# A change to a kernel

A Trainium2 kernel in Tile. Each change is traced through the code before it is run; then its result is given, and at the end why.

## The inputs

From the reference program:

~~~python
D_MODEL = 2048
BATCH = 1
SEQ = 256
DEPTH = 1
D_MIX = D_MODEL
ATTN_WIDTH = D_MIX // 2
SSM_WIDTH = D_MIX - ATTN_WIDTH
DIFF_HEAD_DIM = 64
N_DIFF_HEADS = ATTN_WIDTH // (2 * DIFF_HEAD_DIM)
SSM_GROUP = 16
N_SSM_GROUPS = SSM_WIDTH // SSM_GROUP
SSM_STATE = 64
D_FF = ((8 * D_MODEL) // 3 + 255) // 256 * 256
Q_BLOCK = 128
DT_MIN = 1e-3
DT_MAX = 1e-1
LN_EPS = 1e-5
RMS_EPS = 1e-5
DEEPNORM_ALPHA = (2 * DEPTH) ** 0.25
DEEPNORM_BETA = (8 * DEPTH) ** -0.25
FFN_RES_WEIGHT = 0.5
N_SUBLAYERS = 3
IN_COLS = 3 * ATTN_WIDTH + SSM_WIDTH
kernel_name = 'hymba_style_diffattn_s5_macaron_deepnorm_adaln'
~~~

The reference program's inputs, by name, type and shape:

~~~text
x: float32 [1, 256, 2048]
c: float32 [1, 2048]
w_cond: float32 [1, 2048, 18432]
b_cond: float32 [1, 18432]
ffn1_w1: float32 [1, 2048, 5632]
ffn1_w3: float32 [1, 2048, 5632]
ffn1_w2: float32 [1, 5632, 2048]
w_in: float32 [1, 2048, 4096]
lambda_q1: float32 [1, 64]
lambda_k1: float32 [1, 64]
lambda_q2: float32 [1, 64]
lambda_k2: float32 [1, 64]
subln_g: float32 [1, 128]
ssm_a_re: float32 [1, 64, 64]
ssm_a_im: float32 [1, 64, 64]
ssm_log_dt: float32 [1, 64]
ssm_b_re: float32 [1, 64, 64, 16]
ssm_b_im: float32 [1, 64, 64, 16]
ssm_c_re: float32 [1, 64, 16, 64]
ssm_c_im: float32 [1, 64, 16, 64]
ssm_d: float32 [1, 1024]
glu_w: float32 [1, 1024, 1024]
glu_b: float32 [1, 1024]
w_out: float32 [1, 2048, 2048]
ffn2_w1: float32 [1, 2048, 5632]
ffn2_w3: float32 [1, 2048, 5632]
ffn2_w2: float32 [1, 5632, 2048]
ln_g: float32 [1, 3, 2048]
ln_b: float32 [1, 3, 2048]
~~~

## The kernel

This version passes the check below. Parts that the changes do not touch are left out, as marked.

~~~python
import math
from contextlib import ExitStack
import numpy as np
import concourse.bass as bass
import concourse.tile as tile
from concourse import mybir
from concourse.masks import make_identity
F32 = mybir.dt.float32
F32R = mybir.dt.float32r
I32 = mybir.dt.int32
AF = mybir.ActivationFunctionType
ALU = mybir.AluOpType
AX = mybir.AxisListType
D = 2048
T = 256
F = 5632
NK = D // 128
NF = F // 128
ALPHA = 2.0 ** 0.25
EPS = 1e-5
LAMBDA_INIT = 0.8 - 0.6 * math.exp(0.0)
PIECES = ((0, 16), (16, 16), (32, 12))
# ... lines 23 to 35 stand in the diff
    def __init__(self, engine):
        self.engine, self.ops = engine, []
    def __getattr__(self, name):
        def call(out, *a, **k):
            n = 1
            for d in out.shape[1:]:
                n *= d
            self.ops.append((0.07 + n / 960.0, lambda: getattr(self.engine, name)(out, *a, **k)))
        return call
    def take(self):
        ops, self.ops = self.ops, []
        return ops
class Job:
    def __init__(self, mm, src, post=None):
        self.mm, self.src = mm, src
        self.pre, self.post = [], [post] if post else []
def tile_layer(tc, A, out):
    nc = tc.nc
    V, S, PE, SP, GP = nc.vector, nc.scalar, nc.tensor, nc.sync, nc.gpsimd
    with ExitStack() as ctx:
        sb = ctx.enter_context(tc.tile_pool(name="sb", bufs=1))
        ring = ctx.enter_context(tc.tile_pool(name="ring", bufs=2))
        tmp = ctx.enter_context(tc.tile_pool(name="tmp", bufs=2))
        dram = ctx.enter_context(tc.tile_pool(name="dram", bufs=1, space=bass.MemoryType.DRAM))
        psp = ctx.enter_context(tc.tile_pool(name="psp", bufs=8, space=bass.MemoryType.PSUM))
        ctx.enter_context(tc.manual_schedule())
        def psum():
            return psp.tile([128, 512], F32, tag="ps", name="ps")
        def slab(name, dt=F32):
            return sb.tile([128, D], dt, tag="slab", name=name, bufs=NSLAB)
        def small(shape, name, bufs=2, dt=F32, tag=None):
# ... lines 67 to 71 left out
        def cells(t):
            n = [0]
            def take(name=None, w=NG, dt=F32):
                n[0] += 1
                v = t[:, (n[0] - 1) * NG:(n[0] - 1) * NG + w]
                return v.bitcast(dt) if dt != F32 else v
            return take
        ident = sb.tile([128, 128], F32, tag="ident", name="ident")
        make_identity(nc, ident)
        ones = sb.tile([128, 128], F32, tag="ones", name="ones")
        V.memset(ones, 1.0)
        mask = sb.tile([128, 384], F32, tag="mask", name="mask")
        GP.memset(mask, 0.0)
        for c0 in (0, 256):
            GP.affine_select(out=mask[:, c0:c0 + 128], in_=mask[:, c0:c0 + 128], compare_op=ALU.is_ge, fill=NEG,
                             base=0, pattern=[[-1, 128]], channel_multiplier=1)
        shapes = dict(cT=(NK,), bcT=(9, NK), lngT=(3, NK), lnbT=(3, NK), s5a=(3, NG), s5d=(8,), glub=(8,), sublng=(1,))
# ... lines 89 to 96 left out
        cT, bcT, lngT, lnbT, s5a, s5d, glub, sublng = (view[k] for k in shapes)
        lamv = w1([128, 4, 64], "lamv")
        SP.dma_start(lamv, A["lamv"].rearrange("(o a) b -> o a b", o=1).to_broadcast([128, 4, 64]))
        sc = sb.tile([128, NK], F32, tag="sc", name="sc")
        S.activation(sc, cT, AF.Silu)
        modT = sb.tile([128, 9, NK], F32, tag="modT", name="modT")
        lam = sb.tile([128, 1], F32, tag="lam", name="lam")
        growD = dram.tile([2, D], F32, tag="growD", name="growD")
        scrA = dram.tile([8, 128, 1536], F32, tag="scrA", name="scrA")
        scrB = dram.tile([8, 128, D], F32, tag="scrB", name="scrB")
# ... lines 107 to 126 stand in the diff
        def gv_step(n):
            def go():
# ... lines 129 to 138 stand in the diff
                    V.scalar_tensor_tensor(out=a, in0=t, scalar=sc[:, kt:kt + 1], in1=a, op0=ALU.mult, op1=ALU.add)
                gv_load(n + GVB)
            return go
        phase = ExitStack()
        ctx.enter_context(phase)
# ... lines 144 to 185 stand in the diff
            V.tensor_scalar(k, xc, 1.4426950408889634, MAGIC, op0=ALU.mult, op1=ALU.add)
            V.tensor_scalar(k, k, MAGIC, None, op0=ALU.subtract)
            V.scalar_tensor_tensor(r, in0=k, scalar=-0.693359375, in1=xc, op0=ALU.mult, op1=ALU.add)
            V.scalar_tensor_tensor(r, in0=k, scalar=2.12194440e-4, in1=r, op0=ALU.mult, op1=ALU.add)
            V.tensor_scalar(p, r, 1.0 / 5040.0, None, op0=ALU.mult)
            for c in (720.0, 120.0, 24.0, 6.0, 2.0, 1.0):
# ... lines 192 to 194 left out
            qi = take(w=n, dt=I32)
            V.tensor_copy(qi, q)
            V.scalar_tensor_tensor(o, in0=p, scalar=1.0, in1=qi.bitcast(F32), op0=ALU.add, op1=ALU.mult)
        def vsincos(V, so, co, x, take):
            k, r, z, a, b, s, c, e = (take() for _ in range(8))
# ... lines 200 to 228 left out
        def cmul(V, ore, oim, ar, ai, br, bi, t1, t2, conj_im=False):
# ... lines 230 to 238 left out
        def s5_prep():
            E = Later(V)
            p2 = cells(st["gv"].tile([128, 38 * NG], F32, tag="cells", name="cells", bufs=1))
            are, aim, ldt = s5a[:, 0, :], s5a[:, 1, :], s5a[:, 2, :]
            dt, mag, cs, sn, lr, li, kr, ki, u, v, r4, c4, s4, q1, q2, q3, q4 = (p2() for _ in range(17))
# ... lines 244 to 248 left out
            vsincos(E, sn, cs, u, p2)
            E.tensor_tensor(lr, mag, cs, op=ALU.mult)
# ... lines 251 to 266 left out
            cmul(E, q3, q4, cs, sn, cs, sn, q1, q2)
            cmul(E, c4, s4, q3, q4, q3, q4, q1, q2)
            first = E.take()
            def wide(x, g0, g, n):
                return x[:, g0:g0 + g].unsqueeze(2).to_broadcast([128, g, n])
            def begin():
                W["a"], W["b"], W["f"] = slab("s5w"), slab("s5w"), [slab("s5f"), slab("s5f")]
# ... lines 274 to 276 left out
                GP.memset(W["b"][:, 0:1024], 0.0)
                for x in W["f"]:
                    GP.memset(x[:, 0:1280], 0.0)
                GP.dma_start(scrA[:, :, 1024:1536].rearrange("b p x -> p b x"),
                             W["b"][:, 0:512].unsqueeze(1).to_broadcast([128, 8, 512]))
                W["dI"] = W["f"][0][:, 1280:1536].rearrange("p (b x) -> p b x", b=8)
                for g in range(4):
                    sl = slice(32 * g, 32 * g + 32)
# ... lines 285 to 288 left out
            def quarter(q):
                def load():
                    GP.dma_start(W["f"][1][:, 1280:1792].rearrange("p (k x) -> p k x", k=4),
                                 A["s5bc"][:, :, q * 128:(q + 1) * 128])
                return load
            def quarter_ops(q):
                g0 = 8 * q
                def go():
                    B = [v3(W["f"][1][:, 1280:1792], i) for i in range(4)]
                    t = [v3(W["f"][0][:, 1536:1920], i) for i in range(3)]
                    w = [[v3(W["a"], 4 * r + j) for j in range(4)] for r in range(2)]
                    c = [[v3(W["a"], 8 + 4 * r + j) for j in range(4)] for r in range(2)]
                    W["c0"] = (B[2], t[2])
                    lrb, lib = wide(lr, g0, 8, 16), wide(li, g0, 8, 16)
                    cmul(E, w[0][3], w[1][3], wide(kr, g0, 8, 16), wide(ki, g0, 8, 16), B[0], B[1], t[0], t[1])
                    E.tensor_scalar(t[2], B[3], -1.0, None, op0=ALU.mult)
                    for i in range(4):
                        if i < 3:
# ... lines 307 to 313 stand in the diff
                    X = W["X"][b % 2].rearrange("p (r g j e h) -> p r g j e h", r=2, g=4, j=4, e=2)
                    Fv = W["f"][b % 2][:, 0:1280].rearrange("p (r g k e h) -> p r g k e h", r=2, g=4, k=5, e=2)
                    gs = slice(4 * (b % 2), 4 * (b % 2) + 4)
                    for e in range(2):
                        ps_ = slice(e * 64, e * 64 + 64)
                        for r in range(2):
                            src = W["a"][ps_, r * 512:(r + 1) * 512].rearrange("p (j g h) -> p g j h", j=4, h=16)
                            S.copy(X[ps_, r, :, :, e, :], src[:, gs])
                            src = W["a"][ps_, 1024 + r * 512:1024 + (r + 1) * 512].rearrange("p (j g h) -> p g j h",
                                                                                            j=4, h=16)
                            S.copy(Fv[ps_, r, :, 1:5, e, :], src[:, gs])
                            S.copy(Fv[ps_, r, :, 0, e, :], W["c0"][r][ps_, gs, :])
                return go
            def mats(b):
                def go():
                    X, Fb, est = W["X"][b % 2], W["f"][b % 2], W["est"]
                    for r in range(2):
                        p = psum()
                        for g in range(4):
                            PE.transpose(p[:, g * 128:(g + 1) * 128], X[:, (r * 4 + g) * 128:(r * 4 + g + 1) * 128],
                                         ident)
                        S.copy(est[:, r * 512:(r + 1) * 512], p)
                    GP.dma_start(scrA[b, :, 0:1024], est)
                    GP.dma_start(scrB[b, :, 0:1280], Fb[:, 0:1280])
                    pk = psum()
                    for g in range(4):
                        for r in range(2):
                            PE.matmul(pk[32 * g:32 * g + 32, 0:128],
                                      X[:, (r * 4 + g) * 128 + 96:(r * 4 + g) * 128 + 128],
                                      Fb[:, (r * 4 + g) * 160:(r * 4 + g) * 160 + 128],
                                      start=r == 0, stop=r == 1, tile_position=(0, 32 * g))
                    ks = small([128, 128], "ks", 2)
                    S.copy(ks, pk[:, 0:128])
                    GP.tensor_tensor(ks[:, 0:32], ks[:, 0:32], W["dI"][:, b, :], op=ALU.add)
                    GP.dma_start(KD[b], ks)
                    for j in range(4):
                        n = 128 - 32 * j
                        GP.dma_start(
                            scrA[b, 32 * j:32 * j + 32, 1024:1536].rearrange("p (g x) -> p g x", g=4)[:, :, 32 * j:128],
                            KD[b].rearrange("(g p) x -> p g x", g=4)[:, :, 0:n])
                return go
            def tables(hf):
                g0 = 16 * hf
                def go():
                    if hf == 0:
                        for k in ("a", "b", "f", "X", "est", "dI", "c0"):
                            W.pop(k)
                        W["cs"], W["rt"] = slab("tabc"), slab("tabr")
                    x = W["cs"].rearrange("p (r g c) -> p r g c", r=2, c=64)
# ... lines 363 to 377 left out
                            E.tensor_copy(q2, q4)
                    def store():
                        d = scrB[4 * hf:4 * hf + 4, :, 1280:2048].rearrange("b p (r x) -> p b r x", r=3)
                        for r in range(3):
                            src = W["cs"][:, r * 1024:(r + 1) * 1024] if r < 2 else W["rt"][:, 0:1024]
# ... lines 383 to 389 stand in the diff
            rest = [(1.0, begin), (0.1, quarter(0)), wait(5.0)]
            for q in range(4):
                rest += [(0.0, quarter_ops(q)), wait(1.0)]
                for b in (2 * q, 2 * q + 1):
                    rest += [(0.1, pads(b)), wait(4.0), (0.1, mats(b)), wait(1.5)]
                if q < 3:
                    rest += [(0.1, quarter(q + 1)), wait(4.0)]
            rest += [(0.0, tables(0)), (0.0, tables(1))]
            return first, rest
# ... lines 399 to 402 left out
            V.tensor_reduce(sm, pr, axis=AX.X, op=ALU.add)
            vexp(V, ex, sm, cells(w1([128, 256], "lamc")), 2)
            V.tensor_tensor(lam, ex[:, 0:1], ex[:, 1:2], op=ALU.subtract)
            V.tensor_scalar(lam, lam, LAMBDA_INIT, None, op0=ALU.add)
        class Stream:
# ... lines 408 to 424 stand in the diff
                    lo = ring.tile([128, CH], F32R, tag="lo", name="lo", bufs=AHEAD)
                    S.copy(hi, raw)
                    V.tensor_tensor(lo, raw, hi.bitcast(F32), op=ALU.subtract)
                    self.parts[self.sp] = (hi, lo)
                    self.sp += 1
                    self.load_to(self.sp + RAW)
            def run(self, n):
                for _ in range(n):
                    j = self.q[self.done]
                    for f in j.pre:
                        f()
                    j.mm(*self.parts.pop(self.done))
                    for f in j.post:
# ... lines 438 to 444 stand in the diff
        def kx(tiles, k, t0=0, t1=T):
            return tiles[k // 8][:, (k % 8) * T + t0:(k % 8) * T + t1]
        def put(hi, lo, src, scale, bias):
            f = w1([128, T], "uf")
            S.activation(f, src, AF.Identity, scale=scale, bias=bias)
            V.tensor_copy(hi, f)
            V.tensor_tensor(lo, f, hi.bitcast(F32), op=ALU.subtract)
        def form_a(p, hi, lo, UH, UL, k0, first, last):
            for k in range(8):
                w = hi[:, k * 128:(k + 1) * 128]
                PE.matmul(p, w, kx(UH, k0 + k), start=first and k == 0, stop=False)
                PE.matmul(p, w, kx(UL, k0 + k), start=False, stop=False)
            for k in range(8):
                PE.matmul(p, lo[:, k * 128:(k + 1) * 128], kx(UH, k0 + k), start=False, stop=last and k == 7)
        def form_b(pd, hi, lo, AH, AL, k0, first, last):
            for i in range(2):
                w = hi[:, i * 512:(i + 1) * 512]
                for t in range(2):
                    PE.matmul(pd[t], kx(AH, k0 + i, t * 128, t * 128 + 128), w, start=first and i == 0, stop=False)
                    PE.matmul(pd[t], kx(AL, k0 + i, t * 128, t * 128 + 128), w, start=False, stop=False)
            for i in range(2):
                for t in range(2):
                    PE.matmul(pd[t], kx(AH, k0 + i, t * 128, t * 128 + 128), lo[:, i * 512:(i + 1) * 512],
# ... lines 468 to 478 left out
        def residual(t, db, p):
            cs = slice(db * 512, (db + 1) * 512)
            Y = st["Y"][t]
            r = w2([128, 512], "r")
            V.tensor_tensor(r, p, st["G"][:, cs], op=ALU.mult)
            V.tensor_tensor(Y[:, cs], r, Y[:, cs], op=ALU.add)
            V.bn_stats(st["st"][t][:, db, :], Y[:, cs])
        def ln(sub):
            Y, sts, nxt = st["Y"], st["st"], sub + 1
            for t in range(2):
# ... lines 489 to 493 left out
                for q in range(4):
                    cs = slice(q * 512, (q + 1) * 512)
                    V.tensor_scalar(Y[t][:, cs], Y[t][:, cs], mv[:, 0:1], rs, op0=ALU.subtract, op1=ALU.mult)
            if sub < 2:
                gs, bt = small([128, NK], "gs"), small([128, NK], "bt")
                V.tensor_tensor(gs, lngT[:, sub, :], modT[:, nxt * 3 + 1, :], op=ALU.mult)
                V.tensor_tensor(bt, lnbT[:, sub, :], modT[:, nxt * 3 + 1, :], op=ALU.mult)
                V.tensor_tensor(bt, bt, modT[:, nxt * 3, :], op=ALU.add)
                st["U"] = pairs("U")
                for k2 in range(NK // 2):
                    p = psum()
                    for i in range(2):
                        for t in range(2):
                            PE.transpose(p[:, i * 256 + t * 128:i * 256 + (t + 1) * 128],
# ... lines 508 to 512 left out
            gb, bb = slab("gb"), slab("bb")
            SP.dma_start(gb, A["lng"][sub:sub + 1, :].to_broadcast([128, D]))
            SP.dma_start(bb, A["lnb"][sub:sub + 1, :].to_broadcast([128, D]))
            if sub == 2:
                for t in range(2):
                    for q in range(2):
                        cs = slice(q * 1024, (q + 1) * 1024)
                        V.tensor_tensor(Y[t][:, cs], Y[t][:, cs], gb[:, cs], op=ALU.mult)
                        V.tensor_tensor(Y[t][:, cs], Y[t][:, cs], bb[:, cs], op=ALU.add)
                        SP.dma_start(out[t * 128:(t + 1) * 128, cs], Y[t][:, cs])
                return
            X = st["X"]
            for t in range(2):
                bg.append((2.2, lambda t=t: V.tensor_tensor(X[t], Y[t], gb, op=ALU.mult)))
                bg.append((2.2, lambda t=t: V.tensor_tensor(X[t], X[t], bb, op=ALU.add)))
        def new_stats():
            st["st"] = [small([128, 4, 6], f"st{t}", 1) for t in range(2)]
        def ffn(w13, w2, nko=0):
            jobs = []
            B = {}
            def mk_ko(q, f):
                def mm(hi, lo):
                    if q == 0:
                        B["ko", f] = psum()
                    for m in range(2):
                        p = B["ko", f][:, m * 256:(m + 1) * 256]
                        for k in range(4):
                            w = hi[:, m * 512 + k * 128:m * 512 + (k + 1) * 128]
                            PE.matmul(p, w, kx(st["U"][0], 4 * q + k), start=q == 0 and k == 0 and m == 0, stop=False,
                                      skip_group_check=True)
                            PE.matmul(p, w, kx(st["U"][1], 4 * q + k), start=False, stop=False, skip_group_check=True)
                    for m in range(2):
                        p = B["ko", f][:, m * 256:(m + 1) * 256]
                        for k in range(4):
                            PE.matmul(p, lo[:, m * 512 + k * 128:m * 512 + (k + 1) * 128], kx(st["U"][0], 4 * q + k),
                                      start=False, stop=q == 3 and k == 3, skip_group_check=True)
                def post():
                    up_post(B.pop(("ko", f)), f)
                return Job(mm, w13[f, :, :, q * 512:(q + 1) * 512].rearrange("m p x -> p m x"),
                           post if q == 3 else None)
# ... lines 553 to 561 left out
            def mk_up(ft, m, h, slot):
                def mm(hi, lo):
                    if m == 0 and h == 0:
                        B["ps"] = psum()
                    form_a(B["ps"][:, m * 256:(m + 1) * 256], hi, lo, *st["U"], 8 * h, h == 0, h == 1)
                def post():
                    up_post(B["ps"], slot)
                return Job(mm, halves(w13[ft, m], h), post if m and h else None)
            def mk_down(pi, db, c, nch, f):
                def mm(hi, lo):
                    if c == 0:
                        B["pd"] = [psum(), psum()]
                    form_b(B["pd"], hi, lo, *st["H"], c * 2, c == 0, c == nch - 1)
                def post():
                    cs = slice(db * 512, (db + 1) * 512)
                    if pi == 0 and db == 0:
                        st["Y"] = [slab("Y"), slab("Y")]
                    for t in range(2):
                        p, y = B["pd"][t], st["Y"][t][:, cs]
# ... lines 581 to 586 left out
                return Job(mm, halves(w2[db, f // 4], f // 2 % 2), post if c == nch - 1 else None)
            def z(t):
                def go():
                    Y, X = st["Y"][t], st["X"][t]
                    V.tensor_tensor(Y, Y, st["G"], op=ALU.mult)
                    V.scalar_tensor_tensor(out=Y, in0=X, scalar=ALPHA, in1=Y, op0=ALU.mult, op1=ALU.add)
                return go
            for q in range(4):
                for f in range(nko):
                    jobs.append(mk_ko(q, f))
            for pi, (f0, nf) in enumerate(PIECES):
                for s in range(nko if pi == 0 else 0, nf):
                    for m in range(2):
                        for h in range(2):
                            jobs.append(mk_up(f0 + s, m, h, s))
                    if pi == 2 and s in (4, 6):
                        jobs[-1].post.append(z(s // 2 - 2))
                for db in range(4):
                    for c in range(nf // 2):
                        jobs.append(mk_down(pi, db, c, nf // 2, f0 + 2 * c))
            return jobs
        def mixer():
            jobs = []
            M = {}
            def mk_s(t, hf):
                def mm(hi, lo):
                    if hf == 0:
                        M["ps"] = psum()
                    form_a(M["ps"][:, 0:256], hi, lo, *st["U"], 8 * hf, hf == 0, hf == 1)
                def post():
                    s = w1([128, 4, 64], "sT")
                    S.copy(s, M["ps"][:, 0:256].rearrange("p (c i) -> p i c", i=4))
                    GP.dma_start(sD[t * 128:(t + 1) * 128], s)
                    if t % 4 == 3:
                        h = t // 4
                        if h == 0:
                            M["U4"] = slab("U4")
                        for i in range(4):
                            GP.dma_start(
# ... lines 626 to 628 left out
                return Job(mm, halves(A["win_a"][t], hf), post if hf else None)
            def mk_qk(h, which, hf):
                def mm(hi, lo):
                    if hf == 0:
                        M["ps"] = psum()
                    form_a(M["ps"][:, 0:256], hi, lo, *st["U"], 8 * hf, hf == 0, hf == 1)
                def post():
                    if h == 0:
                        M[which] = slab(which)
                    S.copy(M[which][:, h * T:(h + 1) * T], M["ps"][:, 0:256])
                return Job(mm, halves(A["win_a"][8 + 2 * h + (which == "k")], hf), post if hf else None)
            def mk_v(db, c):
                def mm(hi, lo):
                    if c == 0:
                        M["pd"] = [psum(), psum()]
                    form_b(M["pd"], hi, lo, *st["U"], c * 2, c == 0, c == 7)
                def post():
# ... lines 646 to 650 left out
            def s5_load(b):
                def go():
                    e, m = slab("s5e"), st["gv"].tile([128, D], F32, tag="s5m", name="s5m")
                    GP.dma_start(e[:, 0:1536], scrA[b])
                    GP.dma_start(m, scrB[b])
                    M["b", b] = (e, m)
                return go
            def s5_in(b):
                def go():
                    e, m = M["b", b]
                    cs, sn, r4 = (m[:, 1280 + 256 * i:1536 + 256 * i] for i in range(3))
                    p = psum()
                    for r in range(2):
                        for g in range(4):
                            PE.matmul(p[:, r * 256 + g * 64:r * 256 + (g + 1) * 64],
                                      e[:, r * 512 + g * 128:r * 512 + (g + 1) * 128],
                                      M["U4"][:, (4 * b + g) * 64:(4 * b + g + 1) * 64], start=True, stop=True)
                    a, c = w2([128, 2, 256], "sa"), w2([128, 2, 256], "sb")
                    bc = cs.unsqueeze(1).to_broadcast([128, 2, 256])
                    bs = sn.unsqueeze(1).to_broadcast([128, 2, 256])
                    pv = p.rearrange("p (r x) -> p r x", r=2)
                    V.tensor_tensor(a, pv, bc, op=ALU.mult)
                    V.tensor_tensor(c, pv, bs, op=ALU.mult)
                    V.tensor_tensor(a[:, 0, :], a[:, 0, :], c[:, 1, :], op=ALU.add)
                    V.tensor_tensor(a[:, 1, :], a[:, 1, :], c[:, 0, :], op=ALU.subtract)
                    for r in range(2):
                        V.tensor_tensor_scan(c[:, r, :], r4, a[:, r, :], 0.0, op0=ALU.mult, op1=ALU.add)
                    d = w2([128, 2, 256], "sd")
                    V.tensor_tensor(a, c, bc, op=ALU.mult)
                    V.tensor_tensor(d, c, bs, op=ALU.mult)
                    h = e[:, 1536:2048].rearrange("p (r g c) -> p r g c", r=2, g=4)
                    GP.memset(h[:, :, :, 0:1], 0.0)
                    V.tensor_tensor(h[:, 0, :, 1:64], a[:, 0, :].rearrange("p (g c) -> p g c", c=64)[:, :, 0:63],
                                    d[:, 1, :].rearrange("p (g c) -> p g c", c=64)[:, :, 0:63], op=ALU.subtract)
                    V.tensor_tensor(h[:, 1, :, 1:64], a[:, 1, :].rearrange("p (g c) -> p g c", c=64)[:, :, 0:63],
                                    d[:, 0, :].rearrange("p (g c) -> p g c", c=64)[:, :, 0:63], op=ALU.add)
                    M["h", b] = h
                return go
            def s5_out(b):
                def go():
                    e, m = M.pop(("b", b))
                    h = M.pop(("h", b))
                    p = psum()
                    for g in range(4):
                        o = p[:, g * 64:(g + 1) * 64]
                        PE.matmul(o, e[:, 1024 + g * 128:1024 + (g + 1) * 128], M["U4"][:, (4 * b + g) * 64:(4 * b + g + 1) * 64],
                                  start=True, stop=False)
                        for r in range(2):
                            PE.matmul(o, m[:, r * 640 + g * 160 + 32:r * 640 + (g + 1) * 160],
                                      h[:, r, g, 0:64], start=False, stop=r == 1)
                    y = w1([128, 4, 64], "y4")
                    S.copy(y, p[:, 0:256].rearrange("p (g c) -> p g c", c=64))
                    for i in range(4):
                        GP.dma_start(yD[b * 128:(b + 1) * 128, i, :].rearrange("(g p) c -> p g c", p=32),
                                     y[32 * i:32 * i + 32])
                return go
            def s5_gelu():
                yt, M["g"] = slab("yt"), slab("g")
                for t in range(8):
                    GP.dma_start(yt[:, t * T:(t + 1) * T], yD[t * 128:(t + 1) * 128].rearrange("p i c -> p (i c)"))
# ... lines 711 to 713 left out
                M["gh"], M["gl"] = [slab("gh", F32R)], [slab("gl", F32R)]
                S.copy(M["gh"][0], M["g"])
                V.tensor_tensor(M["gl"][0], M["g"], M["gh"][0].bitcast(F32), op=ALU.subtract)
            def scores(h):
                def go():
                    q, k = M["q"], M["k"]
                    mx, sm = small([128, 2, 2], "mx"), small([128, 2, 2], "sm")
                    pr = st["gv"].tile([128, 2, 384], F32, tag="pr", name="pr")
                    for c in range(2):
                        p = psum()
                        rows = slice(64 * c, 64 * c + 64)
                        PE.matmul(p[:, 0:128], q[rows, h * T:h * T + 128], k[rows, h * T:h * T + 128],
                                  start=True, stop=True)
                        PE.matmul(p[:, 128:384], q[rows, h * T + 128:h * T + 256], k[rows, h * T:(h + 1) * T],
                                  start=True, stop=True)
                        V.tensor_tensor(pr[:, c, :], p[:, 0:384], mask, op=ALU.add)
                    V.tensor_reduce(mx[:, :, 0], pr[:, :, 0:128], axis=AX.X, op=ALU.max)
                    V.tensor_reduce(mx[:, :, 1], pr[:, :, 128:384], axis=AX.X, op=ALU.max)
                    nb = small([128, 2, 2], "nb")
                    V.tensor_scalar(nb, mx, -0.125, None, op0=ALU.mult)
                    for c in range(2):
                        for t, cs in enumerate((slice(0, 128), slice(128, 384))):
                            S.activation(pr[:, c, cs], pr[:, c, cs], AF.Exp, scale=0.125, bias=nb[:, c, t:t + 1],
                                         accum_out=sm[:, c, t:t + 1])
                    ri, nl = small([128, 2, 2], "ri"), small([128, 2], "nl")
                    V.reciprocal(ri, sm)
                    V.tensor_scalar(nl, ri[:, 1, :], lam, -1.0, op0=ALU.mult, op1=ALU.mult)
                    for t, cs in enumerate((slice(0, 128), slice(128, 384))):
                        S.mul(pr[:, 1, cs], pr[:, 1, cs], nl[:, t:t + 1])
                        V.scalar_tensor_tensor(out=pr[:, 0, cs], in0=pr[:, 0, cs], scalar=ri[:, 0, t:t + 1],
                                               in1=pr[:, 1, cs], op0=ALU.mult, op1=ALU.add)
                    M["w", h] = pr
                return go
            def w_turn(h):
                def go():
                    pr = M.pop(("w", h))
                    if h % 4 == 0:
                        M["wT", h // 4] = slab("wT")
                    p = psum()
                    for i in range(3):
                        PE.transpose(p[:, i * 128:(i + 1) * 128], pr[:, 0, i * 128:(i + 1) * 128], ident)
                    S.copy(M["wT", h // 4][:, (h % 4) * 384:(h % 4 + 1) * 384], p[:, 0:384])
                return go
            def av():
                M["O"], M["ssq"] = slab("O"), small([128, 16], "ssq", 1)
                for h in range(NH):
                    w = M["wT", h // 4][:, (h % 4) * 384:(h % 4 + 1) * 384]
                    v = [M["v"][:, t * 1024 + h * 128:t * 1024 + (h + 1) * 128] for t in range(2)]
                    p = psum()
                    PE.matmul(p[:, 0:128], w[:, 0:128], v[0], start=True, stop=True)
                    PE.matmul(p[:, 128:256], w[:, 128:256], v[0], start=True, stop=False)
                    PE.matmul(p[:, 128:256], w[:, 256:384], v[1], start=False, stop=True)
# ... lines 766 to 776 left out
            def o_turn():
                M["AH"], M["AL"] = [slab("oh", F32R), slab("sh", F32R)], [slab("ol", F32R), slab("sl", F32R)]
                for h2 in range(NH // 2):
                    p = psum()
                    for i in range(4):
                        PE.transpose(p[:, i * 128:(i + 1) * 128],
# ... lines 783 to 785 left out
            def mk_glu(j):
                def mm(hi, lo):
                    M["ps"] = psum()
                    form_a(M["ps"][:, 0:256], hi, lo, M["gh"], M["gl"], 0, True, True)
                def post():
# ... lines 791 to 797 left out
                return Job(mm, halves(A["gluw"][j // 2], j % 2), post)
            def mk_o(db, c):
                def mm(hi, lo):
                    if c == 0:
                        M["pd"] = [psum(), psum()]
                    form_b(M["pd"], hi, lo, M["AH"], M["AL"], c * 2, c == 0, c == 7)
                def post():
                    for t in range(2):
                        residual(t, db, M["pd"][t])
                return Job(mm, halves(A["wout"][db, c // 2], c % 2), post if c == 7 else None)
            def z():
                st["G"] = slab("G")
                GP.dma_start(st["G"], growD[0:1, :].to_broadcast([128, D]))
                st["Y"] = [slab("Y"), slab("Y")]
# ... lines 812 to 822 left out
            for b in range(8):
                jobs[16 + 5 * b if b > 1 else 14 + b].pre.insert(0, s5_load(b))
                jobs[22 + 5 * b].pre.append(s5_in(b))
                jobs[26 + 5 * b].pre.append(s5_out(b))
            for h in range(NH):
                jobs[24 + 5 * h].pre.append(scores(h))
                jobs[28 + 5 * h if h < 7 else 64].pre.append(w_turn(h))
            jobs[64].pre += [s5_gelu, av, o_turn]
            jobs[66].pre.append(z)
            return jobs
        open_phase("ph0")
        fill, rest = s5_prep()
        fill.insert(0, (0.5, lam_prep))
        def g0_load(n):
            if n < 64 and ("g0", n) not in st:
                q, kt = divmod(n, NK)
                t = st["gv"].tile([128, 1024], F32, tag="gv", name="gv", bufs=GVB)
                SP.dma_start(t.rearrange("p (b x) -> p b x", b=2),
                             A["w_cond"][kt * 128:(kt + 1) * 128, 0:2 * D]
                             .rearrange("p (b q x) -> p b q x", b=2, q=4)[:, :, q, :])
                st["g0", n] = t
        def g0_step(n):
            q, kt = divmod(n, NK)
            for i in range(GVB):
                g0_load(n + i)
            t = st["g0", n]
            st["g0", n] = True
            on_pe = q < PEQ
# ... lines 851 to 862 stand in the diff
                              start=kt == 0 and j == 0, stop=kt == NK - 1, skip_group_check=True)
            if kt == NK - 1:
                for j in range(4 if on_pe else 8):
                    PE.matmul(p[:, j:j + 1], st["acc0", q][:, j * 128:(j + 1) * 128], ones[:, 0:1],
                              start=not on_pe and j == 0, stop=True, skip_group_check=True)
        def g0_end(q):
            ks = slice(4 * q, 4 * q + 4)
            p = st["p0", q]
            V.tensor_tensor(modT[:, 0, ks], p[:, 0:4], bcT[:, 0, ks], op=ALU.add)
            V.scalar_tensor_tensor(out=modT[:, 1, ks], in0=p[:, 4:8], scalar=1.0, in1=bcT[:, 1, ks],
                                   op0=ALU.add, op1=ALU.add)
            for k in range(4 * q, 4 * q + 4):
                put(kx(st["U"][0], k), kx(st["U"][1], k), kx(xT, k), modT[:, 1, k:k + 1], modT[:, 0, k:k + 1])
        parts = [ffn(A["f1w13"], A["f1w2"], NKO), mixer(), ffn(A["f2w13"], A["f2w2"])]
        for p in parts:
            stream.add(p)
# ... lines 879 to 885 stand in the diff
                    fill.pop(0)[1]()
        def steps(a, b):
            for n in range(a, b):
                if n < 64:
                    g0_step(n)
                    if n == 1:
                        for i in range(2):
# ... lines 893 to 935 stand in the diff
        ln(2)
def layout(inp):
    a = {k: np.asarray(v) for k, v in inp.items()}
    o = {}
    x = a["x"][0]
    o["x"] = x
    o["xT"] = x.T.reshape(NK, 128, T).transpose(1, 0, 2)
    o["cT"] = a["c"][0].reshape(NK, 128).T
    o["w_cond"] = a["w_cond"][0]
    o["bcT"] = a["b_cond"][0].reshape(9, NK, 128).transpose(2, 0, 1)
    o["bg"] = a["b_cond"][0].reshape(9, D)[2::3]
    o["lng"], o["lnb"] = a["ln_g"][0], a["ln_b"][0]
    o["lngT"] = a["ln_g"][0].reshape(3, NK, 128).transpose(2, 0, 1)
    o["lnbT"] = a["ln_b"][0].reshape(3, NK, 128).transpose(2, 0, 1)
    for i in (1, 2):
        up = [a[f"ffn{i}_w{j}"][0].reshape(NK, 128, NF, 128).transpose(2, 1, 0, 3) for j in (1, 3)]
# ... lines 952 to 961 left out
    o["win_a"] = np.concatenate([s, np.stack([q, k], 1).reshape(16, 128, NK, 128)]).reshape(24, 128, D)
# ... lines 963 to 976 left out
    o["cst"] = np.concatenate([o.pop(k).reshape(128, -1) for k in ("cT", "bcT", "lngT", "lnbT", "s5a", "s5d", "glub",
# ... lines 978 to 991 left out
~~~

## The check

Each version is built for the chip and then run in the instruction-level simulator with its race detector on. The run must end, and the outputs must be finite and agree with the reference within bounds. A version can fail by a data race, a semaphore race, a deadlock, NaN or inf, wrong values, a read of memory that it has not written, or a refusal by the build. The simulator fills memory that was never written with NaN and refuses most reads of bytes that still belong to an earlier tile. Tile gives a tile its slot at its first write; tiles of one tag take their slots in the order in which the code first writes them, while other ready work may be reordered; a deadlock over slots is found when the kernel is built. The race detector takes semaphore waits and drains, with what follows from them, as order. Queue order serves between TensorE's matmuls and transposes, except in the row-tile case below; on another engine it does not order a compute instruction's write after an earlier compute instruction's read, whatever the distance. It also counts as data races, when nothing orders them, two engines on one PSUM bank and 32-partition quadrant, reads included; two matmuls from different row tiles of one tiling mode into one bank and quadrant; and two Pool instructions in which different Q7 cores both read or both write the same 16 partitions, the cores being counted from each operand's start partition. A wait on an engine's compute instruction covers its earlier compute instructions. Most reads of SBUF or PSUM bytes last written under another tensor's name are refused, padding included.

## Change 1, to the kernel above

~~~diff
--- before.py
+++ after.py
@@ -23,13 +23,13 @@
 NH = 8
 NG = 32
 NSLAB = 14
-GVB = 4
+GVB = 3
 CH = 1024
-RAW = 6
+RAW = 5
 AHEAD = 4
 NKO = 6
 PEQ = 0
-R_F1 = 2.5
+R_F1 = (0.9, 0.7)
 MAGIC = 12582912.0
 NEG = -1.0e30
 class Later:
@@ -107,20 +107,23 @@
         KD = dram.tile([8, 128, 128], F32, tag="KD", name="KD")
         sD = dram.tile([1024, 4, 64], F32, tag="sD", name="sD")
         yD = dram.tile([1024, 4, 64], F32, tag="yD", name="yD")
-        st = {"rate": 1.0, "credit": 0.0}
+        st = {"rate": (0.0, 0.0)}
         gv_tiles, gv_order = {}, []
-        bg = []
-        def drain(budget=None):
-            st["credit"] = 1e9 if budget is None else min(st["credit"], budget) + budget
-            while bg and st["credit"] > 0.0:
-                cost, f = bg.pop(0)
-                f()
-                st["credit"] -= cost
-            if budget is None:
-                st["credit"] = 0.0
+        bg, bg5 = [], []
+        credit = {0: 0.0, 1: 0.0}
+        def drain(*budgets):
+            for i, q in enumerate((bg, bg5)):
+                b = budgets[i] if budgets else 1e9
+                credit[i] = min(credit[i], b) + b
+                while q and credit[i] > 0.0:
+                    cost, f = q.pop(0)
+                    f()
+                    credit[i] -= cost
+                if not budgets:
+                    credit[i] = 0.0
         def gv_load(n):
             if n < len(gv_order) and n not in gv_tiles:
-                blk, kt, h = gv_order[n]
+                blk, h, kt = gv_order[n]
                 t = st["gv"].tile([128, 1024], F32, tag="gv", name="gv", bufs=GVB)
                 SP.dma_start(t, A["w_cond"][kt * 128:(kt + 1) * 128, blk * D + h * 1024:blk * D + (h + 1) * 1024])
                 gv_tiles[n] = t
@@ -129,10 +132,10 @@
                 for i in range(GVB):
                     gv_load(n + i)
                 t = gv_tiles.pop(n)
-                blk, kt, h = gv_order[n]
-                if kt == 0 and h == 0:
-                    st["acc"] = slab("acc")
-                a = st["acc"][:, h * 1024:(h + 1) * 1024]
+                blk, h, kt = gv_order[n]
+                if kt == 0:
+                    st["acc", blk, h] = st["gv"].tile([128, 1024], F32, tag="acc", name="acc")
+                a = st["acc", blk, h]
                 if kt == 0:
                     V.tensor_scalar(a, t, sc[:, 0:1], None, op0=ALU.mult)
                 else:
@@ -144,42 +147,49 @@
         def open_phase(name):
             phase.close()
             st["gv"] = phase.enter_context(tc.tile_pool(name=name, bufs=2))
-        def mod_cols(blk, p):
-            V.tensor_tensor(modT[:, blk, :], p[:, 0:NK], bcT[:, blk, :], op=ALU.add)
-            if blk % 3 == 1:
-                V.tensor_scalar(modT[:, blk, :], modT[:, blk, :], 1.0, None, op0=ALU.add)
-        def gv_cols(blk):
+        def gv_sum(blk, h):
             def go():
-                p = psum()
-                for j in range(NK):
-                    PE.matmul(p[:, j:j + 1], st["acc"][:, j * 128:(j + 1) * 128], ones[:, 0:1], start=True, stop=True)
-                mod_cols(blk, p)
-            return go
-        def gv_rows(blk):
-            sub = blk // 3
-            w = 1.0 if sub == 1 else 0.5
-            def go():
-                g = slab("G")
-                for q in range(4):
+                a = st.pop(("acc", blk, h))
+                if blk % 3 < 2:
+                    p = psum()
+                    ks = slice(8 * h, 8 * h + 8)
+                    for j in range(8):
+                        PE.matmul(p[:, j:j + 1], a[:, j * 128:(j + 1) * 128], ones[:, 0:1], start=True, stop=True)
+                    V.tensor_tensor(modT[:, blk, ks], p[:, 0:8], bcT[:, blk, ks], op=ALU.add)
+                    if blk % 3 == 1:
+                        V.tensor_scalar(modT[:, blk, ks], modT[:, blk, ks], 1.0, None, op0=ALU.add)
+                    return
+                sub = blk // 3
+                if h == 0:
+                    st["g"] = slab("G")
+                g = st["g"]
+                for q in range(2 * h, 2 * h + 2):
                     p = psum()
                     cs = slice(q * 512, (q + 1) * 512)
-                    PE.matmul(p, ones, st["acc"][:, cs], start=True, stop=False)
+                    PE.matmul(p, ones, a[:, (q % 2) * 512:(q % 2 + 1) * 512], start=True, stop=False)
                     brow = w2([1, 512], "brow")
                     SP.dma_start(brow, A["bg"][sub:sub + 1, cs])
                     PE.matmul(p, ones[0:1, :], brow, start=False, stop=True)
-                    V.tensor_scalar(g[:, cs], p, 1.0, w, op0=ALU.add, op1=ALU.mult)
-                if sub == 1:
-                    GP.dma_start(growD[0:1, :], g[0:1, :])
-                else:
-                    st["G"] = g
+                    V.tensor_scalar(g[:, cs], p, 1.0, 1.0 if sub == 1 else 0.5, op0=ALU.add, op1=ALU.mult)
+                if h == 1:
+                    st.pop("g")
+                    if sub == 1:
+                        GP.dma_start(growD[0:1, :], g[0:1, :])
+                    else:
+                        st["G"] = g
             return go
-        def add_block(blk):
-            for kt in range(NK):
+        def add_block(*blks):
+            late = None
+            for blk in blks:
                 for h in range(2):
-                    gv_order.append((blk, kt, h))
-                    bg.append((1.2, gv_step(len(gv_order) - 1)))
-            bg.append((4.0, lambda: None))
-            bg.append((0.5, gv_rows(blk) if blk % 3 == 2 else gv_cols(blk)))
+                    for kt in range(NK):
+                        gv_order.append((blk, h, kt))
+                        bg.append((1.2, gv_step(len(gv_order) - 1)))
+                        if kt == 3 and late:
+                            bg.append((0.3, late))
+                    late = gv_sum(blk, h)
+            bg.append((3.0, lambda: None))
+            bg.append((0.3, late))
         def vexp(V, o, x, take, n=NG):
             xc, k, r, p, q = (take(w=n) for _ in range(5))
             V.tensor_scalar(xc, x, 89.0, -104.0, op0=ALU.min, op1=ALU.max)
@@ -307,7 +317,7 @@
                             cmul(E, w[0][2 - i], w[1][2 - i], w[0][3 - i], w[1][3 - i], lrb, lib, t[0], t[1])
                         src = (B[2], t[2]) if i == 0 else (c[0][i - 1], c[1][i - 1])
                         cmul(E, c[0][i], c[1][i], src[0], src[1], lrb, lib, t[0], t[1], True)
-                    bg[0:0] = E.take()
+                    bg5[0:0] = E.take()
                 return go
             def pads(b):
                 def go():
@@ -383,7 +393,7 @@
                             GP.dma_start(d[:, :, r, :], src.rearrange("p (b x) -> p b x", b=4))
                         if hf == 1:
                             W.clear()
-                    bg[0:0] = E.take() + [(0.1, store)]
+                    bg5[0:0] = E.take() + [(0.1, store)]
                 return go
             def wait(n=2.5):
                 return (n, lambda: None)
@@ -408,17 +418,18 @@
             def __init__(self):
                 self.jobs, self.q, self.raws, self.parts = [], [], {}, {}
                 self.ld = self.sp = self.done = 0
+                self.limit = 10 ** 6
             def add(self, jobs):
                 self.q += jobs
             def load_to(self, k):
-                while self.ld < min(k, len(self.q)):
+                while self.ld < min(k, len(self.q), self.limit):
                     t = ring.tile([128, CH], F32, tag="raw", name="raw", bufs=RAW)
                     src = self.q[self.ld].src
                     SP.dma_start(t if len(src.shape) == 2 else t.rearrange("p (a b) -> p a b", a=src.shape[1]), src)
                     self.raws[self.ld] = t
                     self.ld += 1
             def split_to(self, k):
-                while self.sp < min(k, len(self.q)):
+                while self.sp < min(k, len(self.q), self.limit):
                     self.load_to(self.sp + 1)
                     raw = self.raws.pop(self.sp)
                     hi = ring.tile([128, CH], F32R, tag="hi", name="hi", bufs=AHEAD)
@@ -438,7 +449,7 @@
                         f()
                     self.done += 1
                     self.split_to(self.done + AHEAD)
-                    drain(st["rate"])
+                    drain(*st["rate"])
         stream = Stream()
         def pairs(name):
             return [slab(name + "h", F32R) for _ in range(2)], [slab(name + "l", F32R) for _ in range(2)]
@@ -851,12 +862,15 @@
             w = 512 if on_pe else 1024
             if kt == 0:
                 st["acc0", q] = w2([128, 512], "acc0") if on_pe else slab("acc0")
-                st["p0", q] = psum()
+                if on_pe:
+                    st["p0", q] = psum()
                 V.tensor_scalar(st["acc0", q][:, 0:w], t[:, 0:w], sc[:, 0:1], None, op0=ALU.mult)
             else:
                 V.scalar_tensor_tensor(out=st["acc0", q][:, 0:w], in0=t[:, 0:w], scalar=sc[:, kt:kt + 1],
                                        in1=st["acc0", q][:, 0:w], op0=ALU.mult, op1=ALU.add)
-            p = st["p0", q]
+            if not on_pe and kt == NK - 1:
+                st["p0", q] = psum()
+            p = st.get(("p0", q))
             if on_pe:
                 for j in range(4):
                     PE.matmul(p[:, 4 + j:5 + j], t[:, 512 + j * 128:640 + j * 128], sc[:, kt:kt + 1],
@@ -879,7 +893,7 @@
         new_stats()
         st["U"] = pairs("U")
         xT = [slab("xT"), slab("xT")]
-        st["rate"] = 0.0
+        st["rate"] = (0.0, 0.0)
         def fill1():
             for _ in range(2):
                 if fill:
@@ -893,43 +907,46 @@
                             SP.dma_start(xT[i].rearrange("p (k t) -> p k t", t=T), A["xT"][:, 8 * i:8 * i + 8, :])
                     if n > 1:
                         fill1()
+                    if (n + GVB) % NK == NK - 1:
+                        stream.limit = NKO * ((n + GVB) // NK + 1)
+                        if stream.limit > 3 * NKO:
+                            stream.limit = 10 ** 6
+                        stream.load_to(stream.sp + RAW)
         nj = NKO
+        stream.limit = 0
         steps(0, 18)
-        stream.load_to(RAW)
         for q in range(4):
             g0_end(q)
-            if q == 0:
-                stream.split_to(AHEAD)
+            stream.split_to(stream.done + AHEAD)
             for i in range(nj):
                 a, b = 18 + 16 * q + (16 * i) // nj, 18 + 16 * q + (16 * i + 16) // nj
                 stream.q[stream.done].post.append(lambda a=a, b=b: steps(a, b))
                 stream.run(1)
         while fill:
             fill1()
-        bg.extend(fill)
-        bg.extend(rest)
-        for b in (2, 4, 3, 5, 7):
-            add_block(b)
+        bg5.extend(fill)
+        bg5.extend(rest)
+        add_block(2, 4, 3, 5, 7)
         def load_x():
             st["X"] = [slab("X"), slab("X")]
             for t in range(2):
                 SP.dma_start(st["X"][t], A["x"][t * 128:(t + 1) * 128, :])
         stream.q[140].post.append(load_x)
-        st["rate"] = R_F1 / 2
+        st["rate"] = R_F1
         stream.run(len(parts[0]) - 4 * nj)
         drain()
         open_phase("ph1")
         ln(0)
-        st["rate"] = 1.5
+        st["rate"] = (1.5, 0.0)
         stream.run(64)
         open_phase("ph2")
         add_block(6)
-        st["rate"] = 1.25
+        st["rate"] = (1.25, 0.0)
         stream.run(40)
         drain()
         ln(1)
         add_block(8)
-        st["rate"] = 0.3
+        st["rate"] = (0.3, 0.0)
         new_stats()
         stream.run(len(parts[2]))
         drain()
~~~

### Trace

1. Inventory, in diff order.
 - Constants: GVB 4→3, RAW 6→5, R_F1 becomes a pair. NSLAB stays 14.
 - `drain` gets two queues, `bg` and `bg5`, each with its own credit.
 - `gv_load`/`gv_step`: order (blk, h, kt); the accumulator moves from `slab("acc")` to a [128,1024] tile of tag "acc" in the phase pool (bufs 2).
 - `gv_cols`/`gv_rows` become `gv_sum(blk, h)`, with `slab("G")` made at h==0. `add_block` interleaves the sums.
 - The S5 generators push to `bg5`.
 - `Stream` gets `limit`.
 - `g0_step` takes its PSUM tile `p0` at kt 15.
 - Driver: limit steps, `bg5` takes fill and rest, all five blocks go in one `add_block`, and the rates are pairs.

2. Space. The ph0 pool held gv 4×4096 plus cells 38·32·4 = 4864, so 21248 bytes. It now holds 3×4096 + 2×4096 + 4864 = 25344. ph1 shows s5m 2×8192 and pr 2×3072, so 22528. The largest phase grows from 22528 to 25344, which is +2816, while the raw ring drops 4096. The net is smaller, so the change needs no extra space.

3. gv ring with three slots. `gv_step(n)` loads n..n+2, consumes n, then loads n+3. The slot of n is released by the V instruction just issued, so each SP load waits only on earlier work. `g0_step` loads n+2 after step n-1 has read its tile. Closed by `gv_load(n + GVB)` standing after the V op.

4. The acc tag, two slots. (2,0) is opened at n=0 and (2,1) at n=16. `late` for (2,0) runs after kt 3 of (2,1), at n=19. (4,0) opens at n=32 and needs the slot of (2,0), whose matmuls were issued long before. In every trip at most two are live. The last one is read by the final `late`. No cycle here.

5. Stream limit. `limit = 0` first. At n=12, (12+3)%16 = 15 gives limit 6; `load_to(0+5)` loads five. n=28 gives 12, n=44 gives 18, n=60 gives 24 > 18 and hence 10**6. Does a job lack its parts? Before q=0 `split_to(4)` runs, and each run splits up to min(done+4, limit). Job 5 is below 6. n=28 falls in the posts of q=0 (job i=4 covers 28..31), so before q=1 `split_to(6+4)` finds limit 12. The same holds at 44 and 60. `parts.pop` always finds its key. Raw: `load_to(sp+5)` keeps five unsplit tiles for five slots.

6. `p0` for PEQ=0: `on_pe` is false, so `psum()` runs at kt 15 before the `ones` matmuls. `g0_end` reads p[:, 0:8], written by `range(8)` with j==0 starting. `st.get` yields None earlier, and the column matmuls are under `on_pe`. Fine.

7. gv_sum operands. For blk 2, q = 0,1 use a[:, 0:512] and a[:, 512:1024]; q = 2,3 likewise from the h=1 tile. Eight columns per half go to modT ks. For blk%3<2 each matmul has start=True in disjoint columns of one bank. A `first_mm` clears written-bits, not data, as the Trainium skill's PSUM page states, and nothing accumulates there. Values are consistent.

8. Slab slots: what holds the 14 during FFN 1? Jobs: 24 ko jobs; ups 24..63; downs of piece 0 are 64..95. U is `pairs("U")`, 4 slabs, read by every up job to 239. H is read by `form_b` through `kx(AH, k0 + i)` with k up to 15, so two hi and two lo slabs: 4. (The lines that create H are left out, but piece 0's 16 chunks × 256 columns at 2048 per slab fix the size.) S5 `begin` takes W["a"], W["b"] and two of W["f"]: 4. Y takes 2 at the post of db 0, c 7, which is job 71. X takes 2 at job 140. G takes 1.

9. The old order at job 71. The old `bg` ran `rest` first at rate 1.25, so block 2 had not begun: U 4 + H 4 + S5 4 + Y 2 = 14. It fits exactly. This also indicates that X and est inside W (creation lines left out) need no further slabs. Later, once S5 is done: U 4, H 4, Y 2, X 2, G 1, acc 1 = 14 again.

10. The new order at job 71. `bg` runs at 0.9 from job 24. `gv_sum(2,0)` stands after 20 steps of cost 1.2, that is 24/0.9, about 27 jobs. So near job 51 `st["g"] = slab("G")` is written by V.tensor_scalar. G must live at least until z(0) and z(1) at about jobs 211 and 219.

11. Is S5 finished by job 71? `bg5` runs at 0.7. From job 24 through the drain after job 70 there are 47 drains, about 33 credit. The pure waits before mats(7) are 5.0, four of 1.0, three of 4.0, eight of 4.0 and seven of 1.5, so 63.5 without counting any V operation. quarter_ops adds roughly ten per quarter. Since 33 < 63, all four slabs are still needed: W["a"] is written by about job 33 and read by `pads`, W["f"][0] and [1] are read by mats(6) and mats(7), and W["b"] was taken by the memset in `begin`. Does W["b"] possibly retire early? Its uses beyond `begin` sit in unprinted lines; by step 9's fit it likely carries W["X"], which runs to mats(7).

12. Count at job 71: U 4 + H 4 + G 1 + S5 4 = 13, leaving one slot. The post writes both Y[0] and Y[1] over columns 0:512. Y[1] needs a fifteenth slab. Could something release one? xT's reads are done after `put`, and the acc0 slabs are done after `g0_end`; both are already outside the count. U, H and G have later readers. The S5 slabs are released by instructions traced after this write, under `manual_schedule`, and some of these are V and PE work behind the blocked one. The slot wait therefore points at work that can only follow it.

13. Should W["b"] retire early after all, the count is 14 at job 71, but job 140 then adds X. With 116 drains at 0.7, about 81 credit against roughly 108 before mats(7) ends, live slabs are U 4, H 4, Y 2, X 2, G 1 = 13, plus at least a, f, f = 16. The same cycle appears. Removing acc from the slabs saves one, while running S5 beside the blocks costs more.

14. Remaining: at ph2, the pr tile of head 7 is read in job 64's pre, before the first gv load of the drain, as before. z(0) at 211 finds `st["G"]`, set after 36 steps, near job 72.

15. Weighing. Values, PSUM use and the stream limit trace clean. The slab ring is overcommitted on a fixed program order, independent of timing, so the build should find a deadlock over slots, first at the writes of Y. The residual doubt lies in the unprinted creation of H and W["X"].

Verdict before the run: it deadlocks (chance of passing: 10 in 100).

### Result

The version deadlocked.

~~~text
DeadlockException: Deadlock detected!
Tile Y_3031 (needed by I-3033, InstTensorCopy from kernel.py::593) is waiting for a slot of tag 'slab' of pool 'sb' (bufs=14); all of that tag's slots are held by G_2334, Hh_1143, Hh_1144, Hl_1145, Hl_1146, Uh_108, Uh_109, Ul_110, Ul_111, Y_3030, s5f_1382, s5f_1383, s5w_1380, s5w_1381.
Tile raw_3038 (needed by I-3039, InstDMACopy from kernel.py::428) is waiting for a slot of tag 'raw' (without tag= or offset=, a tile's tag is its name) of pool 'ring' (bufs=5); all of that tag's slots are held by raw_2929, raw_2951, raw_2969, raw_2990, raw_3011.
If the tiles on a line above must be live at the same time, raise bufs= for their tag or give some of them another tag.
  line 1005, in kernel: with tile.TileContext(nc) as tc:
~~~

## Trying a fix

Step 12: Y_3031 needs a fifteenth slab beside G_2334, four U, four H, s5w_1380, s5w_1381, s5f_1382, s5f_1383 and Y_3030. raw_3038 likely waits behind it. Step 13 finds the same slip at X; both need S5 ended before G and X.

~~~diff
--- before.py
+++ after.py
@@ -30,5 +30,5 @@
 NKO = 6
 PEQ = 0
-R_F1 = (0.9, 0.7)
+R_F1 = (0.9, 1.2)
 MAGIC = 12582912.0
 NEG = -1.0e30
@@ -122,4 +122,7 @@
                 if not budgets:
                     credit[i] = 0.0
+        def end_s5():
+            while bg5:
+                bg5.pop(0)[1]()
         def gv_load(n):
             if n < len(gv_order) and n not in gv_tiles:
@@ -162,4 +165,5 @@
                 sub = blk // 3
                 if h == 0:
+                    end_s5()
                     st["g"] = slab("G")
                 g = st["g"]
@@ -927,6 +931,7 @@
         bg5.extend(fill)
         bg5.extend(rest)
-        add_block(2, 4, 3, 5, 7)
+        add_block(4, 3, 2, 5, 7)
         def load_x():
+            end_s5()
             st["X"] = [slab("X"), slab("X")]
             for t in range(2):
~~~

G now starts near job 137, so job 71 counts U 4, H 4, S5 4, Y 2 = 14. end_s5 empties bg5 before G and X whatever the costs. Then U, H, Y, X and G make 13, and block 5's transient row slab 14. G is complete near job 158, before z(0) at 211. No space is added. The left-out lines may hide another slab, and the run stopped too early to test the later phases. Chance of passing: 80 in 100.

The patched version passed the check.

The pass confirms the slot order for the check; the patched version was not run on a chip. It cures the fault for the check and keeps both queues, but `end_s5` gives up their overlap where S5 work is left at G or X. "Both need S5 ended" is too strong: X before G beside `tabc` and `tabr` counts 14. No hunk was tested alone, and S5's total cost rests on left-out lines.

## Why change 1 failed

The `slab` tag has 14 slots. A tile takes one at its first write and gives it back only after its last use, so a write whose slot can come free only through work that can only follow it (work that depends on it, or that stands behind it on its engine under `manual_schedule`) can never run. The rule comes from the check's description, the code and the message. Before the change `rest` stood ahead of block 2 in one queue, so S5's slabs were released before G was made. After it `bg` makes G while `bg5` still has S5 work to issue, so at job 71 G and S5's four slabs are live together and `Y_3031` finds no slot.

On a chip. The build stops while the instructions are being ordered, so no program exists and nothing reaches a chip.

On a chip. The build stops while the instructions are being ordered, so no program exists and nothing reaches a chip.

The trace in hindsight. The forecast was right, and steps 10 to 12 decided it. Step 5 has one slip: "job i=4 covers 28..31". The call is `steps(28, 31)`, so it covers 28 to 30; the limit still rises in that post.

Steps 8, 9 and 11 rested on left-out lines for H and `W["X"]`. The result settles both: four H slabs and both s5w slabs are held.

Step 13's second shortage, X at job 140, was never reached by a run of the failing version. The patched version keeps `load_x` at 140 and calls `end_s5` before it, so every S5 operation still queued, those of `tables` included, is issued before X is first written. The lines that set the cost of `tables` are left out, but that count no longer rests on it.

To carry over. When a change alters the order in which tiles of a shared tag are opened and released, for instance by splitting one background queue into two that advance together, recount the live tiles of that tag at every allocation, foreground or background. Each queue's rate and costs show which long-lived tiles have been opened and which have not yet been released.
